# A change to a kernel

A Trainium2 kernel in raw Bass. Each change is traced through the code before it is run; then its result is given, and at the end why.

## The inputs

From the reference program:

~~~python
D_MODEL = 1024
BATCH = 1
SEQ = 1024
DEPTH = 1
PLE_DIM = 256
MIX_WIDTH = D_MODEL
POOL_WIDTH = MIX_WIDTH // 2
POOL_WINDOWS = (2, 4, 8, 16)
N_POOL_GROUPS = len(POOL_WINDOWS)
POOL_GROUP = POOL_WIDTH // N_POOL_GROUPS
HEAD_DIM = 64
ATTN_WIDTH = MIX_WIDTH - POOL_WIDTH
N_Q_HEADS = ATTN_WIDTH // HEAD_DIM
N_KV_HEADS = 2
GQA_GROUP = N_Q_HEADS // N_KV_HEADS
KV_WIDTH = N_KV_HEADS * HEAD_DIM
IN_WIDTH = POOL_WIDTH + ATTN_WIDTH + 2 * KV_WIDTH
WINDOW = 128
BLOCK = 128
D_FF = 4 * D_MODEL
LN_EPS = 1e-5
DEEPNORM_ALPHA = (2 * DEPTH) ** 0.25
DEEPNORM_BETA = (8 * DEPTH) ** -0.25
NEG_INF = -1e30
CHUNK = 64
N_PREV_CHUNKS = 8
BAND = (N_PREV_CHUNKS + 1) * CHUNK
H_A = 8
H_B = 8
W_A = H_A * HEAD_DIM
W_B = H_B * HEAD_DIM
W_MIX = W_A + W_B
W_IN = 3 * W_MIX
REL_CLIP = 128
SB_BLOCK = 128
D_FF_2 = 2816
CONV_WIDTH = 3
N_MOD = 6
EPS = 1e-6
_drawn_inputs = setup_inputs
def setup_inputs(seed=0):
    out = dict(first_inputs(seed))
    for name, value in second_inputs(seed + 1).items():
        if name != "x":
            out[name + "_2"] = value
    return out
def setup_inputs(seed=0):
    import zlib
    import numpy as np
    out = dict(_drawn_inputs(seed))
    spreads = {}
    factors = {'attn_sinks': 8.0, 'ln1_b': 2.676, 'b_ple_gate': 8.0, 'conv_b_2': 5.569}
    for name, (base, spread) in spreads.items():
        noise = np.random.default_rng([zlib.crc32(name.encode()), seed]).standard_normal(out[name].shape)
        drawn = base * np.exp(spread * noise) if base else spread * noise
        out[name] = __import__('jax').numpy.asarray(drawn.astype(out[name].dtype))
    for name, factor in factors.items():
        out[name] = (out[name] * factor).astype(out[name].dtype)
    return out
~~~

## The kernel

This version passes the check below. Parts that the changes do not touch are left out, as marked.

~~~python
import concourse.bass as bass
from concourse import mybir
from contextlib import ExitStack
F32 = mybir.dt.float32
F32R = mybir.dt.float32r
I32 = mybir.dt.int32
ALU = mybir.AluOpType
ACT = mybir.ActivationFunctionType
ds = bass.ds
P = 128
D = 1024
S = 1024
KT = D // P
RT = S // P
HB = 512
# ... lines 16 to 22 left out
WA = 5
BIG = 1e30
# ... lines 25 to 50 left out
        per = [at[0] - loads[0], at[1] - loads[1]]
# ... lines 52 to 58 left out
SEG = stream_table()
class Chain:
    def __init__(self, eng, sem):
        self.eng, self.sem, self.base, self.n, self.at = eng, sem, 0, 0, None
    def enter(self, i, per, first=0):
        self.base += self.n - first * per
        self.at, self.per, self.n = i, per, 0
    def leave(self, times):
        assert self.n == self.per, (self.n, self.per)
        self.base, self.at, self.n = self.base + times * self.per, None, 0
    def link(self, ins):
        ins.then_inc(self.sem, 1)
        self.n += 1
        if self.at is None:
            self.eng.wait_ge(self.sem, self.base + self.n)
        else:
            self.eng.wait_ge(self.sem, self.at * self.per + (self.base + self.n))
def build(nc, x, p, w_in, w_pool, pool_scale, attn_sinks, w_out, ln1_g, ln1_b, w_ff1, w_ff2,
# ... lines 77 to 83 left out
    with ctx:
        ctx.enter_context(nc.allow_non_contiguous_dma("per-feature vectors go to partitions"))
        def sem(name):
            return ctx.enter_context(nc.semaphore(name))
        top = [(nc.sbuf_base + 63) // 64 * 64]
# ... lines 89 to 92 left out
        def place(name, shape, dt, at):
            return nc.alloc_sbuf_tensor_at(name, shape, dt, offset=at)
        KB = 1024
        R_T = region(64 * KB)
        R_A = region(32 * KB)
        R_H = region(32 * KB)
        R_M = region(32 * KB)
        R_S = region(20 * KB)
        R_W = region(10 * KB)
        R_B = region(26 * KB + 64)
        def small(name, shape, dt=F32):
            n = 4
            for s_ in shape[1:]:
                n *= s_
            return place(name, shape, dt, region((n + 31) // 32 * 32))
# ... lines 108 to 114 left out
        rows2 = place("rows2", [P, RT, D], F32, R_H)
# ... lines 116 to 127 left out
        att2 = [qkv_set("2a", R_M, R_M + 8 * KB), qkv_set("2b", R_A, R_A + 8 * KB)]
# ... lines 129 to 161 left out
        d_hi = place("d_hi", [P, S], F32R, R_B + 16 * KB)
        d_lo = place("d_lo", [P, S], F32R, R_B + 20 * KB)
        pT1_hi = place("pT1_hi", [P, RT * 2 * P], F32R, R_B + 8 * KB)
        pT1_lo = place("pT1_lo", [P, RT * 2 * P], F32R, R_B + 16 * KB)
        logit1 = place("logit1", [P, 3, 2 * P + 4], F32, R_H)
        prob1 = place("prob1", [P, RING, 2 * P + 4], F32, R_H + 3200)
        NA = WA * P
# ... lines 169 to 176 stand in the diff
        wt_lo = place("wt_lo", [P, 2, HB], F32R, R_B + 18464)
        mix_gate = place("mix_gate", [P, D], F32, R_B + 22560)
        oa_junk = place("oa_junk", [P, HB], F32, R_B + 22560)
# ... lines 180 to 184 left out
        diag = place("diag", [P, 16, P], F32, R_S + 4 * KB)
        wt_hi = place("wt_hi", [P, 2, HB], F32R, R_A + 28 * KB)
        pw = place("pw", [P, 4, P], F32, R_H)
# ... lines 188 to 194 stand in the diff
        ones = small("ones", [P, P])
        modT = small("modT", [P, 48])
        b_ada = small("b_ada", [P, 48])
        c_col = small("c_col", [P, 8])
        c_act = small("c_act", [P, 8])
        pscale = small("pscale", [P, 4])
# ... lines 201 to 209 left out
        sink = small("sink", [P, 8])
# ... lines 211 to 218 left out
        rinv = small("rinv", [P, 16])
        mx = small("mx", [P, 16])
        nmx = small("nmx", [P, 16])
        den = small("den", [P, 16])
        sden = small("sden", [P, 16])
        eps = small("eps", [P, 2])
        ln_cols = small("ln_cols", [P, 32])
        wcnt_i = small("wcnt_i", [P, 16], I32)
        assert top[0] <= nc.sbuf_usable_end, top[0]
        pd = ctx.enter_context(nc.psum_tensor("pd", [P, 2, 2 * HB], F32))
        pt = ctx.enter_context(nc.psum_tensor("pt", [P, 4, HB], F32))
# ... lines 230 to 235 stand in the diff
        tile_done = sem("tile_done")
        m_rows = sem("m_rows")
        t_free = sem("t_free")
# ... lines 239 to 243 left out
        o_head = sem("o_head")
# ... lines 245 to 247 left out
        jb_lo = sem("jb_lo")
# ... lines 249 to 264 left out
        s_done = sem("s_done")
        nm_ready = sem("nm_ready")
        p_ready = sem("p_ready")
        pt_done = sem("pt_done")
        pt_hi_s = sem("pt_hi_s")
        pt_lo_s = sem("pt_lo_s")
        pv_done = sem("pv_done")
# ... lines 272 to 274 left out
        oc_hi = sem("oc_hi")
        oc_lo = sem("oc_lo")
        sink_e = sem("sink_e")
# ... lines 278 to 284 stand in the diff
        g_in = sem("g_in")
        o_done = sem("o_done")
        row_done = sem("row_done")
# ... lines 288 to 316 left out
        ss_done = sem("ss_done")
        sq_done = sem("sq_done")
# ... lines 319 to 327 stand in the diff
        b_w = sem("b_w")
        b_t = sem("b_t")
# ... lines 330 to 348 left out
        CH = {n: SEG[n]["chunk"] for n in SEG}
# ... lines 350 to 357 left out
        BSTEPS = [(hh, qt, c) for qt in range(8) for c in range(1 + (qt > 3)) for hh in range(2)]
        NB = len(BSTEPS)
        NS = 4 * NB
        def stick_step(z):
            hh, qt, c = BSTEPS[z % NB]
            nt = qt - 3 if c else min(qt + 1, 4)
            return z // NB, hh, qt, c, nt, 0 if c else qt + 1 - nt
        def half_of(z):
            pair, hh, qt = stick_step(z)[:3]
# ... lines 367 to 370 left out
        JOBS2 = [("V", 0), ("V", 1), ("Q", 0), ("Q", 1), ("K", 0), ("K", 1), ("T", 0), ("T", 1)]
        NJ1, NJ2, NL2 = len(JOBS1), len(JOBS2), 6
        def job_plan(jobs, before, steps, total):
            work = [(e, kind, half, k) for e, (kind, half) in enumerate(jobs) if kind != "T" for k in range(KT)]
            parts = [[] for _ in range(total)]
            rest = work[before:]
            for g, w in enumerate(rest):
                parts[g * steps // len(rest)].append(w)
            for e, (kind, half) in enumerate(jobs):
# ... lines 380 to 397 stand in the diff
            seg = SEG[name]
            u, slot, load, t = seg["rows"][c]
            def val(per, base):
                return base if i is None else i * per + base
# ... lines 402 to 408 left out
            else:
                T = TILE[name] + t
# ... lines 411 to 431 left out
        def _(sp):
# ... lines 433 to 482 left out
            for r in range(RT):
# ... lines 484 to 487 left out
                sp.dma_start(acc[:, r, :], x[r * P:(r + 1) * P, :]).then_inc(x_back[r], 16)
            for c in range(6, 8):
                out_unit(c)
            def ff_units(name, i, i0):
                m, t = 0, 0 if name == "ffa" else 3
                for c, (u, slot, _, _) in enumerate(SEG[name]["rows"]):
                    room(name, None if isinstance(i, int) else i, c)
                    sp.sem_inc(loads, 1)
                    if u == "S":
                        sp.dma_start(raw_k(slot, 0, 8), ff1_t[:, :, ds((i * 4 + (4 * i0 + t)) * P, P)])\
                            .then_inc(raw_in[slot], 16)
                        t += 1
                    else:
# ... lines 501 to 510 stand in the diff
                    sp.dma_start(raw_k(slot, 0, 8), gate_t[:, :, ds((i * 2 + c) * P, P)]).then_inc(raw_in[slot], 16)
                    sp.dma_start(raw_k(slot, 8, 10), ple_t[:, :, ds((i * 2 + c) * P, P)]).then_inc(raw_in[slot], 16)
            def in2_load(name, base, i, c):
                _, slot, _, _ = SEG[name]["rows"][c]
                room(name, i, c)
                at = (base + (c + 2) % 3 * 512) // P + c // 3
                sp.dma_start(raw_k(slot, 0, 8), in2_t[:, :, ds((i * 2 + at) * P, P)]).then_inc(raw_in[slot], 16)
            for i in range(SEG["in2a"]["n"]):
                for c in range(SEG["in2a"]["units"]):
                    if (i, c) == (0, 3):
                        sp.wait_ge(back_cp, KT)
                        for r in range(RT):
                            sp.dma_start(x_mid[r * P:(r + 1) * P, :], acc[:, r, :]).then_inc(mid_out, 16)
# ... lines 524 to 563 left out
        def _(pool):
            def split(name, i, c):
# ... lines 566 to 585 left out
                else:
                    T = TILE[name] + t
# ... lines 588 to 602 left out
                pool.tensor_tensor(hi.rearrange("p (k n) -> p k n", n=P), src.rearrange("p (k n) -> p k n", n=P),
                                   ones[:, :].unsqueeze(1).to_broadcast([P, nk, P]), ALU.mult).then_inc(split_hi, 1)
                pool.wait_ge(split_hi, val(seg["units"], g + 1))
                pool.tensor_tensor(lo, src, hi.bitcast(F32), ALU.subtract).then_inc(w_ready, 1)
            g_n = [0]
            def then(ins):
# ... lines 609 to 615 stand in the diff
            then(pool.memset(eps[:, 1:2], RMS_EPS))
            then(pool.iota(wcnt_i[:, :], pattern=[[1, 16]], base=1, channel_multiplier=0))
            then(pool.iota(bias1[:, 0, :].bitcast(I32), pattern=[[1, 2 * P]], base=-P, channel_multiplier=-1))
            pool.wait_ge(gsetup, g_n[0])
# ... lines 620 to 627 stand in the diff
            pool.sem_inc(base_consts, 1)
            split("in", None, 0)
# ... lines 630 to 635 left out
            then(pool.affine_select(out=bias1[:, :, :], in_=bias1[:, :, :], compare_op=ALU.is_ge, fill=-BIG,
                                    base=P, pattern=[[0, 8], [-1, 2 * P]], channel_multiplier=1))
            pool.wait_ge(gsetup, g_n[0])
            pool.affine_select(out=bias1[:, :, :], in_=bias1[:, :, :], compare_op=ALU.is_gt, fill=-BIG,
                               base=0, pattern=[[0, 8], [1, 2 * P]], channel_multiplier=-1).then_inc(consts, 1)
# ... lines 641 to 652 left out
        def _(pe):
            pe.wait_ge(base_consts, 1)
            def passes(out_ap, a_hi, a_lo, b_hi, b_lo, start, stop, check=False):
                pe.matmul(out_ap, a_hi, b_hi, start=start, stop=False, skip_group_check=check)
                pe.matmul(out_ap, a_hi, b_lo, start=False, stop=False, skip_group_check=check)
                return pe.matmul(out_ap, a_lo, b_hi, start=False, stop=stop, skip_group_check=check)
# ... lines 659 to 790 left out
            def jobs2(i, q, part):
                for e, kind, half, k in part:
                    if k == 0 or kind == "T":
                        if kind != "T" and half == 0:
                            pe.wait_ge(w_ready, i * 6 + (UN["in2a"] + 3 * q + e // 2 + 1))
                        if e in (2, 3):
                            pe.wait_ge(jb_hi, i * (2 * NJ2) + (4 * NJ1 + NJ2 * q + e - 1))
                        elif e < 2:
                            pe.wait_ge(jb_lo, i * (2 * NL2) + (4 * NJ1 + NL2 * q + e - 1))
                        else:
                            pe.wait_ge(jb_lo, i * (2 * NL2) + (4 * NJ1 + NL2 * q + e - 3))
                    if kind == "T":
                        for r in range(4):
                            last = pe.transpose(pd[:, 0, half * HB + r * P:half * HB + (r + 1) * P],
                                                v_cols[:, (4 * half + r) * P:(4 * half + r + 1) * P], ident[:, :])
                    else:
# ... lines 807 to 866 stand in the diff
                if t == 5:
                    pool_mix(3)
                elif 1 <= t <= 3:
# ... lines 870 to 876 left out
            def scores1(g):
                j, hh, qt, n = step1(g)
# ... lines 879 to 883 left out
                b, k0 = slice(64 * hh, 64 * hh + 64), (qt + 1 - n) * P
# ... lines 885 to 1090 left out
            for half in range(2):
                pe.wait_ge(jb_hi, 4 * NJ1 + (3 if half else 1))
                for k in range(KT):
                    alone("K", half, k)
            for half in range(2):
                pe.wait_ge(jb_lo, 4 * NJ1 + 3 + half)
                for r in range(4):
# ... lines 1098 to 1123 stand in the diff
                if z0:
                    pe.wait_ge(b_stick, z0)
                if z0 % NB == 0:
                    pe.wait_ge(jb_lo, 4 * NJ1 + NL2 * (4 + pair) + 4)
                k0 = kt0 * P
                o = [pd[:, 1, hh * HB:hh * HB + nt * P] for hh in range(2)]
# ... lines 1130 to 1136 left out
                if c == 0:
                    for hh in range(2):
                        pe.matmul(o[hh][:, (nt - 1) * P:nt * P], ident_r[:, :], drop_r[:, :], start=False, stop=True,
                                  skip_group_check=True).then_inc(b_s, 1)
# ... lines 1141 to 1275 left out
        def _(act):
# ... lines 1277 to 1312 left out
            for t in range(5):
                tile_out(0, 0, t, evac_att)
                if t:
                    act.wait_ge(pool_mm, t)
                    act.activation(ypool[:, t - 1, :], pt[:, 0:2, :].rearrange("p a b -> p (a b)"), ACT.Copy,
                                   scale=pscale[:, t - 1:t]).then_inc(pool_out, 1)
            tile_out(0, 0, 5, evac_att)
            def stick_weight_hi(ends, q):
                for e, kind, half in ends:
                    u = next_unit(q, e) if kind != "T" and half else None
                    if u is not None:
                        hi, _, src, landed, _ = stick_unit(u)
                        act.wait_ge(*landed)
                        if u == 17:
                            act.wait_ge(w_ready, UN["in2a"] + 17)
                        act.activation(hi, src, ACT.Copy).then_inc(split_hi, 1)
            def job_hi(i, n, kv, ends, q, q_slot=0):
                for e, kind, half in ends:
                    act.wait_ge(jb_done, i * (2 * NJ2) + (n + e + 1))
                    src = pd[:, q_slot if kind == "Q" else 0, half * HB:(half + 1) * HB]
                    cols = slice(half * HB, (half + 1) * HB)
                    if kind == "V":
                        act.activation(v_cols[:, cols], src, ACT.Copy).then_inc(jb_hi, 1)
                    elif kind == "T":
                        act.activation(kv["v"][:, 4 * half:4 * half + 4, 0, :, :],
                                       src.rearrange("p (r h c) -> p r h c", h=2, c=64), ACT.Copy).then_inc(jb_hi, 1)
                    elif kind == "Q":
# ... lines 1340 to 1372 stand in the diff
            def beside1(j, s):
                if j < 3:
                    job_hi(0, NJ1 * (j + 1), att1[(j + 1) % 2], ended(PLAN1[1][s]), None)
                elif s < 8 and s % 2 == 0:
                    if s == 0:
                        act.wait_ge(jb_done, 4 * NJ1)
                    act.activation(actT_hi[:, s // 2, :], ypool[:, s // 2, :], ACT.Copy).then_inc(yp_hi, 1)
                elif s in (8, 10, 12):
                    value_hi((s - 8) // 2)
            def exps1(g):
                n, s = step1(g)[3] * P, g % 16
                act.wait_ge(nm_ready, g + 1)
                if g >= RING:
                    act.wait_ge(pt_done, g + 1 - RING)
                act.activation(prob1[:, g % RING, 0:n + 1], logit1[:, g % 3, 0:n + 1], ACT.Exp,
                               bias=nmx[:, s:s + 1], accum_out=den[:, s:s + 1]).then_inc(p_ready, 1)
            def parts1(g):
                qt, n = step1(g)[2:]
# ... lines 1391 to 1394 left out
                c0 = (2 * qt + 1 - n) * P
# ... lines 1396 to 1412 left out
                if g >= 10 and g % 8 == 6:
                    evac1((g - 14) // 8, 1)
            value_hi(3)
# ... lines 1416 to 1421 stand in the diff
            def turned_rows(name, bs, cols):
                for b in bs:
                    job, kt = TPJ[name] + b, b % 8
# ... lines 1425 to 1430 left out
                    if b % 2:
                        act.activation(actT_hi[:, kt, b // 8 * HB:(b // 8 + 1) * HB], pt[:, job % 4, :], ACT.Identity,
                                       bias=bk, scale=gk).then_inc(tp_odd, 1)
            def norm_rows(name, base, cols):
                for r in range(RT):
                    std_of(base + r)
                    act.wait_ge(shift_rdy, base + r + 1)
                    act.activation(acc[:, r, :], acc[:, r, :], ACT.Identity, bias=nmx[:, r:r + 1],
                                   scale=rinv[:, r:r + 1]).then_inc(row_done, 1)
# ... lines 1440 to 1470 left out
            with act.Fori(0, 7) as i:
                ff_tiles(i)
            ff_tiles(7, True)
            weight_hi("gate", 0, 0)
            weight_hi("gate", 0, 1)
# ... lines 1476 to 1483 stand in the diff
                if c >= 2:
                    act.wait_ge(xt_ready, c - 1)
                act.activation(gate_s[:, c % 2, :], pd[:, c % 2, :], ACT.Sigmoid, bias=b_gate[:, c:c + 1])\
# ... lines 1487 to 1539 left out
            def last_root(half):
                act.wait_ge(sq_rows, half + 1)
                act.activation(rms[:, 4 * half:4 * half + 4], pd[:, 0, half * HB:half * HB + 4], ACT.Sqrt,
                               bias=eps[:, 1:2], scale=1.0 / D).then_inc(rms_rows, 1)
# ... lines 1544 to 1553 left out
            last_square(0)
            last_sig(1)
            act.sem_inc(t_free, 1)
# ... lines 1557 to 1583 stand in the diff
                act.wait_ge(b_s, z + 1)
                if z >= 2:
                    act.wait_ge(b_w, z - 1)
                act.activation(keep[:, z % 2, 0:n], x, ACT.Sigmoid, scale=-1.0).then_inc(b_keep, 1)
# ... lines 1588 to 1590 left out
            def turned_hi(z):
# ... lines 1592 to 1595 left out
                act.activation(wt_hi[:, z % 2, 0:n], pt[:, 2 + z % 2, 0:n], ACT.Copy).then_inc(b_wh, 1)
# ... lines 1597 to 1600 left out
            def mixed_hi(b, bank):
                job, half, kt = TPJ["o2"] + b, b // 4 % 2, b // 8 * 4 + b % 4
# ... lines 1603 to 1725 left out
        def _(dve):
# ... lines 1727 to 1773 left out
            def stick_weight_lo(ends, q):
                for e, kind, half in ends:
                    u = next_unit(q, e) if kind != "T" and half else None
                    if u is not None:
                        hi, lo, src, _, n = stick_unit(u)
                        dve.wait_ge(split_hi, n)
                        dve.tensor_tensor(lo, src, hi.bitcast(F32), ALU.subtract).then_inc(w_ready, 1)
            def job_lo(i, n, kv, ends, q, q_slot=0):
                for e, kind, half in ends:
                    if kind == "V":
                        continue
                    dve.wait_ge(jb_hi, i * (2 * NJ2) + (n + e + 1))
                    src = pd[:, q_slot if kind == "Q" else 0, half * HB:(half + 1) * HB]
                    cols = slice(half * HB, (half + 1) * HB)
                    if kind == "Q":
                        hi, lo = kv["q"]
                        dve.scalar_tensor_tensor(out=lo[:, cols], in0=src, scalar=QSCALE, in1=hi[:, cols].bitcast(F32),
                                                 op0=ALU.mult, op1=ALU.subtract).then_inc(jb_lo, 1)
                    elif kind == "K":
                        hi, lo = kv["k"]
                        dve.tensor_tensor(lo[:, cols], src, hi[:, cols].bitcast(F32), ALU.subtract).then_inc(jb_lo, 1)
                    else:
# ... lines 1796 to 1850 stand in the diff
                                  ALU.subtract).then_inc(oc_lo, 1)
            def beside1(j, s):
                if j < 3:
                    job_lo(0, NJ1 * (j + 1), att1[(j + 1) % 2], ended(PLAN1[1][s]), None)
                elif s < 8 and s % 2 == 0:
                    g = s // 2
                    dve.wait_ge(yp_hi, g + 1)
                    dve.tensor_tensor(actT_lo[:, g, :], ypool[:, g, :], actT_hi[:, g, :].bitcast(F32),
                                      ALU.subtract).then_inc(yp_lo, 1)
                elif s in (8, 10, 12):
                    value_lo((s - 8) // 2)
            def top1(g):
                j, hh, qt, n = step1(g)
# ... lines 1864 to 1960 left out
            def ada_step(i, k):
# ... lines 1962 to 1964 left out
                else:
                    dve.wait_ge(ada_used, i * 8 + (k + 2))
                    ins = dve.scalar_tensor_tensor(out=ada_acc[:, :], in0=ada_raw[:, k % 2, :],
# ... lines 1968 to 2083 left out
            row_diag(1)
            for n in range(1, 2 * KT + 1):
                if n < 2 * KT:
# ... lines 2087 to 2107 stand in the diff
                        pt[:, g % 2, :].rearrange("p (r c) -> p r c", c=P))
            def tails(z):
                pair, hh, qt, c, nt, kt0 = stick_step(z)
                f, n, c1 = hh, nt * P, S - (qt + 1 - kt0 - nt) * P
# ... lines 2112 to 2117 left out
                dve.tensor_tensor(w, w, tail[:, f % 2, c1 - n + 1:c1 + 1], ALU.mult).then_inc(b_w, 1)
# ... lines 2119 to 2243 left out
            def up_tiles(i, name, nh, first, f0, last=False):
                at = 0 if i is None else i
                per = 0 if i is None else 8
                for j in range(nh):
                    dve.wait_ge(x_used, at * per + (first + 2 * j))
                    for v in range(2):
# ... lines 2250 to 2257 left out
                        ins = dve.scalar_tensor_tensor(out=y[:, 2:S], in0=u[:, 0:S - 2], scalar=cw[:, 0, ds(f, 1)],
# ... lines 2259 to 2326 left out
~~~

## The check

Each version is built for the chip and then run in the instruction-level simulator with its race detector on. The run must end, and the outputs must be finite and agree with the reference within bounds. A version can fail by a data race, a semaphore race, a deadlock, NaN or inf, wrong values, a read of memory that it has not written, or a refusal by the build. The simulator fills memory that was never written with NaN and refuses most reads of bytes that still belong to an earlier tile.

## Change 1, to the kernel above

~~~diff
--- before.py
+++ after.py
@@ -169,8 +169,7 @@
         prob2 = place("prob2", [P, 2, NA], F32, R_B)
         pT2_hi = place("pT2_hi", [P, 2, NA], F32R, R_B + 5 * KB)
         pT2_lo = place("pT2_lo", [P, 2, NA], F32R, R_B + 10 * KB)
-        bias2 = place("bias2", [P, 2, NA], F32, R_B + 15 * KB)
-        bias_up = place("bias_up", [P, 2, NA], F32, R_B + 20 * KB)
+        bias2 = [place(f"bias2{b}", [P, 2, NA], F32, R_B + (15 + 5 * b) * KB) for b in range(2)]
         stick = place("stick", [P, 3, HB], F32, R_B)
         tail = place("tail", [P, 2, S + 4], F32, R_B + 6 * KB)
         keep = place("keep", [P, 2, HB], F32, R_B + 14368)
@@ -188,7 +187,6 @@
         pwr_hi = place("pwr_hi", [P, 4, P], F32R, R_H + 2 * KB)
         pwr_lo = place("pwr_lo", [P, 4, P], F32R, R_H + 4 * KB)
         ident = small("ident", [P, P])
-        flip = small("flip", [P, P])
         drop = small("drop", [P, P])
         ident_r = small("ident_r", [P, P], F32R)
         drop_r = small("drop_r", [P, P], F32R)
@@ -230,6 +228,7 @@
         x_mid = nc.dram_tensor("x_mid", [S, D], F32).ap()
         ptT = pt[:, 2:4, :].rearrange("p a b -> p (a b)")
         ext = nc.dram_tensor("rel_ext", [8, 768], F32)
+        rel_rows = nc.dram_tensor("rel_rows", [8, P, 768], F32)
         raw_in = [sem("raw_in0"), sem("raw_in1")]
         split_hi = sem("split_hi")
         w_ready = sem("w_ready")
@@ -278,7 +277,6 @@
         yp_hi = sem("yp_hi")
         yp_lo = sem("yp_lo")
         row_rd = sem("row_rd")
-        bias_cp = sem("bias_cp")
         gb_rows = sem("gb_rows")
         cv_done = sem("cv_done")
         silu_done = sem("silu_done")
@@ -319,9 +317,8 @@
         diag_rdy = sem("diag_rdy")
         bc_mm = sem("bc_mm")
         ext_in = sem("ext_in")
-        bias_in = sem("bias_in")
-        bias_mm = sem("bias_mm")
-        bias_rdy = sem("bias_rdy")
+        bias_in = [sem("bias_in0"), sem("bias_in1")]
+        rel_in = sem("rel_in")
         b_s = sem("b_s")
         b_keep = sem("b_keep")
         b_stick = sem("b_stick")
@@ -380,18 +377,18 @@
                 if kind == "T":
                     parts[total - 2 + half].append((e, kind, half, KT - 1))
             return work[:before], parts
-        def s_at(W, s):
-            return (s % 2) * HB if W * P <= HB else 0
-        def ahead(W):
-            return 2 if W * P <= HB else 1
         PLAN1 = job_plan(JOBS1, 0, 11, 16)
         N1 = 64
-        PLAN_A = job_plan(JOBS2, KT, 14, 16)
+        PLAN_A = job_plan(JOBS2, 0, 14, 16)
+        N2 = 64
         PLAN_B = job_plan(JOBS2, 0, 21, NB)
         ALONE = [("V", 0), ("Q", 0), ("V", 1), ("Q", 1), ("K", 0), ("K", 1), ("T", 0), ("T", 1)]
         def step1(g):
             j, s = g // 16, g % 16
             return j, s // 8, s % 8, min(s % 8, 1) + 1
+        def step2(z):
+            qt = z % 8
+            return z // 16, z // 8 % 2, qt, min(qt, WA - 1) + 1
         def ended(part):
             return [(e, kind, half) for e, kind, half, k in part if k == KT - 1]
         def unit_of(name, i, c):
@@ -501,10 +498,16 @@
                         sp.dma_start(raw[:, slot, 0:D], w_ff2[ds((i * 4 + (4 * i0 + m)) * P, P), :])\
                             .then_inc(raw_in[slot], 16)
                         m += 1
+            def rel_copies(h):
+                sp.dma_start(bass.AP(rel_rows, h * (P * 768), [[768, P], [1, 767]]),
+                             bass.AP(ext, h * 768, [[0, P], [1, 767]])).then_inc(rel_in, 16)
             ff_units("ffa", 0, 0)
+            sp.wait_ge(ext_in, 32)
             with sp.Fori(0, SEG["ff"]["n"]) as i:
                 ff_units("ff", i, 0)
+                rel_copies(i)
             ff_units("ffb", 0, SEG["ff"]["n"])
+            rel_copies(7)
             with sp.Fori(0, SEG["gate"]["n"]) as i:
                 for c, (u, slot, _, _) in enumerate(SEG["gate"]["rows"]):
                     room("gate", i, c)
@@ -609,7 +612,6 @@
                 g_n[0] += 1
                 ins.then_inc(gsetup, 1)
             then(pool.memset(ident[:, :], 0.0))
-            then(pool.memset(flip[:, :], 0.0))
             then(pool.memset(ones[:, :], 1.0))
             then(pool.memset(drop[:, :], 0.0))
             then(pool.memset(eps[:, 0:1], LN_EPS))
@@ -620,8 +622,6 @@
             then(pool.tensor_copy(bias1[:, 7, :], bias1[:, 0, :].bitcast(I32)))
             then(pool.affine_select(out=ident[:, :], in_=ident[:, :], compare_op=ALU.not_equal, fill=1.0,
                                     base=0, pattern=[[-1, P]], channel_multiplier=1))
-            then(pool.affine_select(out=flip[:, :], in_=flip[:, :], compare_op=ALU.not_equal, fill=1.0,
-                                    base=-(P - 1), pattern=[[1, P]], channel_multiplier=1))
             then(pool.affine_select(out=drop[:, :], in_=drop[:, :], compare_op=ALU.is_gt, fill=-BIG,
                                     base=0, pattern=[[-1, P]], channel_multiplier=1))
             pool.wait_ge(gsetup, g_n[0])
@@ -807,60 +807,6 @@
                         last = product(half, (3 * q + e // 2 + 1) % 2, half, k)
                     if k == KT - 1:
                         last.then_inc(jb_done, 1)
-            def soft_pair(W, prob, pT_hi, pT_lo, kv, st, i, per, pair, qk_ready, v_ready, before, beside):
-                (q_hi, q_lo), (k_hi, k_lo), v = kv["q"], kv["k"], kv["v"]
-                def scores(s):
-                    hh, qt = s // 8, s % 8
-                    n = min(qt, W - 1) + 1
-                    k0 = (qt - n + 1) * P
-                    if s >= ahead(W):
-                        pe.wait_ge(nm_ready, i * per + (st + s + 1 - ahead(W)))
-                    elif s == 0:
-                        qk_ready()
-                    b = slice(64 * hh, 64 * hh + 64)
-                    for c0 in range(0, n * P, HB):
-                        c1 = min(c0 + HB, n * P)
-                        last = passes(pd[:, 1, s_at(W, s) + c0:s_at(W, s) + c1], q_hi[b, qt * P:(qt + 1) * P],
-                                      q_lo[b, qt * P:(qt + 1) * P], k_hi[b, k0 + c0:k0 + c1],
-                                      k_lo[b, k0 + c0:k0 + c1], True, True)
-                    last.then_inc(s_done, 1)
-                def turn(s):
-                    pe.wait_ge(p_ready, i * per + (st + s + 1))
-                    if s >= ahead(W):
-                        pe.wait_ge(pt_lo_s, i * per + (st + s + 1 - ahead(W)))
-                    for j in range(min(s % 8, W - 1) + 1):
-                        last = pe.transpose(ptT[:, s_at(W, s) + j * P:s_at(W, s) + (j + 1) * P],
-                                            prob[:, s % 2, j * P:(j + 1) * P], ident[:, :])
-                    last.then_inc(pt_done, 1)
-                def outputs(s):
-                    hh, qt = s // 8, s % 8
-                    n = min(qt, W - 1) + 1
-                    if s == 0:
-                        v_ready()
-                        if st or pair:
-                            pe.wait_ge(o_done, i * 2 + pair)
-                    if s == 8:
-                        pe.wait_ge(o_head, i * 2 + (pair + 1))
-                    pe.wait_ge(pt_lo_s, i * per + (st + s + 1))
-                    o = pt[:, qt // 4, (qt % 4) * P:(qt % 4 + 1) * P]
-                    for j in range(n):
-                        kt = qt - n + 1 + j
-                        pe.matmul(o.rearrange("p (a b) -> p a b", b=64), pT_hi[:, s % 2, j * P:(j + 1) * P],
-                                  v[:, kt, :, hh, :],
-                                  start=j == 0, stop=False, skip_group_check=True)
-                        last = pe.matmul(o[:, 0:64], pT_lo[:, s % 2, j * P:(j + 1) * P], v[:, kt, 0, hh, :],
-                                         start=False, stop=j == n - 1, skip_group_check=True)
-                    last.then_inc(pv_done, 1)
-                scores(0)
-                before()
-                for s in range(16):
-                    if s + 1 < 16:
-                        scores(s + 1)
-                    beside(s)
-                    turn(s)
-                    if s:
-                        outputs(s - 1)
-                outputs(15)
             for t in range(6):
                 if t:
                     tile(0, 0, t, 0, t)
@@ -1098,26 +1044,53 @@
                     last = pe.transpose(pd[:, 0, half * HB + r * P:half * HB + (r + 1) * P],
                                         v_cols[:, (4 * half + r) * P:(4 * half + r + 1) * P], ident[:, :])
                 last.then_inc(jb_done, 1)
-            def bias_flip(i, pp):
-                pe.wait_ge(bias_in, i * 32 + (16 * pp + 16))
-                for hh in range(2):
-                    if hh:
-                        pe.wait_ge(bias_cp, i * 4 + (2 * pp + hh))
-                    for c0 in range(0, NA, HB):
-                        c1 = min(c0 + HB, NA)
-                        last = pe.matmul(pt[:, 2 + c0 // HB, 0:c1 - c0], flip[:, :], bias_up[:, hh, c0:c1],
-                                         start=True, stop=True)
-                    last.then_inc(bias_mm, 1)
-            def split_up_to(i, pp, n):
-                pe.wait_ge(jb_lo, i * (2 * NL2) + (4 * NJ1 + NL2 * pp + n))
-            with pe.Fori(0, 2) as i:
-                for pp in range(2):
-                    def before():
-                        jobs2(i, pp + 1, PLAN_A[0])
-                        bias_flip(i, pp)
-                    soft_pair(WA, prob2, pT2_hi, pT2_lo, att2[pp], 64 + 16 * pp, i, 32, 4 + pp,
-                              lambda: split_up_to(i, pp, 4), lambda: split_up_to(i, pp, 6),
-                              before, lambda s: jobs2(i, pp + 1, PLAN_A[1][s]))
+            def scores2(z):
+                pair, hh, qt, n = step2(z)
+                (q_hi, q_lo), (k_hi, k_lo) = att2[pair % 2]["q"], att2[pair % 2]["k"]
+                if z:
+                    pe.wait_ge(nm_ready, N1 + z)
+                if z % 16 == 0:
+                    pe.wait_ge(jb_lo, 4 * NJ1 + NL2 * pair + 4)
+                b, k0 = slice(64 * hh, 64 * hh + 64), (qt - n + 1) * P
+                for c0 in range(0, n * P, HB):
+                    c1 = min(c0 + HB, n * P)
+                    last = passes(pd[:, 1, c0:c1], q_hi[b, qt * P:(qt + 1) * P], q_lo[b, qt * P:(qt + 1) * P],
+                                  k_hi[b, k0 + c0:k0 + c1], k_lo[b, k0 + c0:k0 + c1], True, True)
+                last.then_inc(s_done, 1)
+            def turn2(z):
+                pe.wait_ge(p_ready, N1 + z + 1)
+                if z:
+                    pe.wait_ge(pt_lo_s, N1 + z)
+                for j in range(step2(z)[3]):
+                    last = pe.transpose(ptT[:, j * P:(j + 1) * P], prob2[:, z % 2, j * P:(j + 1) * P], ident[:, :])
+                last.then_inc(pt_done, 1)
+            def outputs2(z):
+                pair, hh, qt, n = step2(z)
+                v = att2[pair % 2]["v"]
+                if z % 16 == 0:
+                    pe.wait_ge(jb_lo, 4 * NJ1 + NL2 * pair + 6)
+                    pe.wait_ge(o_done, 4 + pair)
+                if z % 16 == 8:
+                    pe.wait_ge(o_head, 4 + pair + 1)
+                pe.wait_ge(pt_lo_s, N1 + z + 1)
+                o = pt[:, qt // 4, (qt % 4) * P:(qt % 4 + 1) * P]
+                for j in range(n):
+                    kt = qt - n + 1 + j
+                    pe.matmul(o.rearrange("p (a b) -> p a b", b=64), pT2_hi[:, z % 2, j * P:(j + 1) * P],
+                              v[:, kt, :, hh, :], start=j == 0, stop=False, skip_group_check=True)
+                    last = pe.matmul(o[:, 0:64], pT2_lo[:, z % 2, j * P:(j + 1) * P], v[:, kt, 0, hh, :],
+                                     start=False, stop=j == n - 1, skip_group_check=True)
+                last.then_inc(pv_done, 1)
+            scores2(0)
+            for z in range(N2 + 1):
+                if z < N2:
+                    jobs2(0, 1 + z // 16, PLAN_A[1][z % 16])
+                if z + 1 < N2:
+                    scores2(z + 1)
+                if z < N2:
+                    turn2(z)
+                if z:
+                    outputs2(z - 1)
             def scores3(z0):
                 pair, _, qt, c, nt, kt0 = stick_step(z0)
                 (q_hi, q_lo), (k_hi, k_lo) = att2[pair % 2]["q"], att2[pair % 2]["k"]
@@ -1340,33 +1313,6 @@
                         act.activation(kv["q"][0][:, cols], src, ACT.Copy, scale=QSCALE).then_inc(jb_hi, 1)
                     else:
                         act.activation(kv["k"][0][:, cols], src, ACT.Copy).then_inc(jb_hi, 1)
-            def soft_pair(prob, pT_hi, W, st, sinks, i, per, jobs):
-                def exps(s):
-                    n = (min(s % 8, W - 1) + 1) * P
-                    act.wait_ge(nm_ready, i * per + (st + s + 1))
-                    act.activation(prob[:, s % 2, 0:n], prob[:, s % 2, 0:n], ACT.Exp, bias=nmx[:, s:s + 1],
-                                   accum_out=den[:, s:s + 1]).then_inc(p_ready, 1)
-                def parts(s):
-                    n = (min(s % 8, W - 1) + 1) * P
-                    act.wait_ge(pt_done, i * per + (st + s + 1))
-                    if s >= 2:
-                        act.wait_ge(pv_done, i * per + (st + s - 1))
-                    act.activation(pT_hi[:, s % 2, 0:n], ptT[:, s_at(W, s):s_at(W, s) + n], ACT.Copy).then_inc(pt_hi_s, 1)
-                def sink_exps(hh):
-                    if sinks is not None:
-                        h = sinks + 4 * hh
-                        act.activation(sden[:, 8 * hh:8 * hh + 8], nmx[:, 8 * hh:8 * hh + 8], ACT.Exp,
-                                       bias=sink[:, h:h + 1]).then_inc(sink_e, 1)
-                for s in range(16):
-                    exps(s)
-                    if s:
-                        parts(s - 1)
-                        jobs(s - 1)
-                    if s == 8:
-                        sink_exps(0)
-                parts(15)
-                jobs(15)
-                sink_exps(1)
             def value_hi(j):
                 act.wait_ge(o_evac, 4 * j + 4)
                 act.activation(actT_hi[:, 4 + j, :], o1T[:, j, :], ACT.Copy).then_inc(oc_hi, 1)
@@ -1416,6 +1362,8 @@
             act.sem_inc(t_free, 4)
             act.dma_start(row_a[:, :], spread(ln1_g, 0, D)).then_inc(gb_in, 16)
             act.dma_start(row_b[:, :], spread(ln1_b, 0, D)).then_inc(gb_in, 16)
+            act.dma_start(ext.ap()[:, 511:767], rel_rev[:, 0:256]).then_inc(ext_in, 16)
+            act.dma_start(ext.ap()[:, 0:511].unsqueeze(2), bass.AP(rel_rev.tensor, 0, [[257, 8], [0, 511], [1, 1]])).then_inc(ext_in, 16)
             def std_of(n):
                 act.wait_ge(stat_in, n + 1)
                 act.activation(std[:, n % 2:n % 2 + 1], mv2[:, n % 2, 1:2], ACT.Sqrt, bias=eps[:, 0:1]).then_inc(std_done, 1)
@@ -1476,8 +1424,6 @@
             norm_rows("h2", 8, 16)
             act.wait_ge(m_rows, 80)
             act.dma_start(p_rows[:, :, :], p.rearrange("(r q) n -> q r n", q=P)).then_inc(p_in, 16)
-            act.dma_start(ext.ap()[:, 511:767], rel_rev[:, 0:256]).then_inc(ext_in, 16)
-            act.dma_start(ext.ap()[:, 0:511].unsqueeze(2), bass.AP(rel_rev.tensor, 0, [[257, 8], [0, 511], [1, 1]])).then_inc(ext_in, 16)
             tp_plain("p", range(4), lambda b: hid_hi[:, b % 2, (b // 2) * HB:(b // 2 + 1) * HB])
             def gate_sig(c):
                 act.wait_ge(tile_done, TILE["gate"] + c + 1)
@@ -1557,27 +1503,42 @@
             last_root(0)
             last_square(1)
             last_root(1)
+            act.wait_ge(rel_in, 16 * 8)
+            for pair in range(2):
+                act.dma_start(bias2[pair][:, :, :], bass.AP(rel_rows, 2 * pair * (P * 768) + P - 1,
+                                                            [[767, P], [P * 768, 2], [1, NA]])).then_inc(bias_in[pair % 2], 16)
             back_copy(6)
             for n in range(2 * KT):
                 mod_cols_of(n)
                 if n == 1:
                     back_copy(7)
-            act.wait_ge(ext_in, 32)
             act.wait_ge(mid_out, 16 * RT)
             job_hi(0, 4 * NJ1, att2[0], [(e, kind, half) for e, (kind, half) in enumerate(ALONE)], "alone", 1)
-            with act.Fori(0, 2) as i:
-                for pp in range(2):
-                    def jobs(part):
-                        job_hi(i, 4 * NJ1 + NJ2 * (pp + 1), att2[(pp + 1) % 2], ended(part), pp + 1)
-                    act.wait_ge(o_done, i * 2 + (4 + pp))
-                    act.dma_start(bias_up[:, :, :], bass.AP(ext, i * (4 * 768) + 2 * pp * 768,
-                                                            [[1, P], [768, 2], [1, NA]])).then_inc(bias_in, 16)
-                    jobs(PLAN_A[0])
-                    for hh in range(2):
-                        act.wait_ge(bias_mm, i * 4 + (2 * pp + hh + 1))
-                        act.activation(bias2[:, hh, :], pt[:, 2:4, :].rearrange("p a b -> p (a b)")[:, 0:NA],
-                                       ACT.Copy).then_inc(bias_cp, 1)
-                    soft_pair(prob2, pT2_hi, WA, 64 + 16 * pp, None, i, 32, lambda s: jobs(PLAN_A[1][s]))
+            def bias_load(pair):
+                act.dma_start(bias2[pair % 2][:, :, :], bass.AP(rel_rows, 2 * pair * (P * 768) + P - 1,
+                                                                [[767, P], [P * 768, 2], [1, NA]])).then_inc(bias_in[pair % 2], 16)
+            def exps2(z):
+                s, n = z % 16, step2(z)[3] * P
+                act.wait_ge(nm_ready, N1 + z + 1)
+                act.activation(prob2[:, z % 2, 0:n], prob2[:, z % 2, 0:n], ACT.Exp, bias=nmx[:, s:s + 1],
+                               accum_out=den[:, s:s + 1]).then_inc(p_ready, 1)
+            def parts2(z):
+                n = step2(z)[3] * P
+                act.wait_ge(pt_done, N1 + z + 1)
+                if z >= 2:
+                    act.wait_ge(pv_done, N1 + z - 1)
+                act.activation(pT2_hi[:, z % 2, 0:n], ptT[:, 0:n], ACT.Copy).then_inc(pt_hi_s, 1)
+            for z in range(N2 + 1):
+                if z:
+                    parts2(z - 1)
+                if z < N2:
+                    exps2(z)
+                    if z % 16 == 1 and 16 < z < 48:
+                        bias_load(z // 16 + 1)
+                if z:
+                    q, part = 1 + (z - 1) // 16, ended(PLAN_A[1][(z - 1) % 16])
+                    job_hi(0, 4 * NJ1 + NJ2 * q, att2[q % 2], part, q)
+                    stick_weight_hi(part, q)
             def signs(z):
                 n = stick_step(z)[4] * P
                 x = pd[:, 1, z % 2 * HB:z % 2 * HB + n]
@@ -1796,55 +1757,6 @@
                         v = kv["v"][:, 4 * half:4 * half + 4, :, :, :]
                         dve.tensor_tensor(v[:, :, 1, :, :], src.rearrange("p (r h c) -> p r h c", h=2, c=64),
                                           v[:, :, 0, :, :].bitcast(F32), ALU.subtract).then_inc(jb_lo, 1)
-            def soft_pair(prob, pT_hi, pT_lo, W, bias_ap, st, sinks, o_out, i, per, jobs):
-                def top(s):
-                    n = (min(s % 8, W - 1) + 1) * P
-                    dve.wait_ge(s_done, i * per + (st + s + 1))
-                    if s >= 2:
-                        dve.wait_ge(pt_done, i * per + (st + s - 1))
-                    dve.memset(nmx[:, s:s + 1], 0.0)
-                    link(dve.tensor_tensor_reduce(out=prob[:, s % 2, 0:n], in0=pd[:, 1, s_at(W, s):s_at(W, s) + n],
-                                                  in1=bias_ap(s // 8)[:, W * P - n:W * P], scale=1.0,
-                                                  scalar=-3e38, op0=ALU.add, op1=ALU.max,
-                                                  accum_out=mx[:, s:s + 1]))
-                    if sinks is None:
-                        dve.tensor_scalar(nmx[:, s:s + 1], mx[:, s:s + 1], -1.0, None, ALU.mult)\
-                            .then_inc(nm_ready, 1)
-                    else:
-                        h = sinks + 4 * (s // 8)
-                        dve.tensor_scalar(nmx[:, s:s + 1], mx[:, s:s + 1], sink[:, h:h + 1], -1.0,
-                                          ALU.max, ALU.mult).then_inc(nm_ready, 1)
-                def low(s):
-                    n = (min(s % 8, W - 1) + 1) * P
-                    dve.wait_ge(pt_hi_s, i * per + (st + s + 1))
-                    dve.tensor_tensor(pT_lo[:, s % 2, 0:n], ptT[:, s_at(W, s):s_at(W, s) + n], pT_hi[:, s % 2, 0:n].bitcast(F32),
-                                      ALU.subtract).then_inc(pt_lo_s, 1)
-                def head_out(hh):
-                    dve.wait_ge(pv_done, i * per + (st + 8 * hh + 8))
-                    c = slice(8 * hh, 8 * hh + 8)
-                    if sinks is not None:
-                        dve.wait_ge(sink_e, 2 * sinks + hh + 1)
-                        link(dve.tensor_tensor(den[:, c], den[:, c], sden[:, c], ALU.add))
-                    link(dve.reciprocal(rinv[:, c], den[:, c]))
-                    o = pt[:, 0:2, :].rearrange("p a (b n) -> p (a b) n", n=P)
-                    link(dve.tensor_copy(o_out(hh), o[:, :, 0:64]))
-                    link(dve.tensor_tensor(o_out(hh), o_out(hh), o[:, :, 64:P], ALU.add))
-                    if hh == 0:
-                        dve.sem_inc(o_head, 1)
-                    last = dve.tensor_tensor(o_out(hh), o_out(hh),
-                                             rinv[:, c].unsqueeze(2).to_broadcast([P, 8, 64]), ALU.mult)
-                    if hh == 1:
-                        last.then_inc(o_done, 1)
-                for s in range(16):
-                    top(s)
-                    if s == 9:
-                        head_out(0)
-                    if s:
-                        low(s - 1)
-                        jobs(s - 1)
-                low(15)
-                jobs(15)
-                head_out(1)
             def value_lo(j):
                 dve.wait_ge(oc_hi, j + 1)
                 dve.tensor_tensor(actT_lo[:, 4 + j, :], o1T[:, j, :], actT_hi[:, 4 + j, :].bitcast(F32),
@@ -2087,21 +1999,57 @@
                     scale_cols(n)
                 mod_rest(n - 1)
             dve.sem_inc(x_used, 8)
-            def rows_of(i, col):
-                return rows2[:, :, ds(i * 256 + col, 64)]
             job_lo(0, 4 * NJ1, att2[0], [(e, kind, half) for e, (kind, half) in enumerate(ALONE)], "alone", 1)
-            with dve.Fori(0, 2) as i:
-                ch.enter(i, 2 * (16 + 2 * 3))
-                for pp in range(2):
-                    dve.wait_ge(bias_cp, i * 4 + (2 * pp + 2))
-                    dve.memset(bias2[0:64, :, 576:640], -BIG).then_inc(bias_rdy, 1)
-                    dve.memset(bias2[64:128, :, 0:64], -BIG).then_inc(bias_rdy, 1)
-                    dve.wait_ge(bias_rdy, i * 4 + (2 * pp + 2))
-                    soft_pair(prob2, pT2_hi, pT2_lo, WA, lambda hh: bias2[:, hh, :], 64 + 16 * pp, None,
-                              lambda hh: rows_of(i, (2 * pp + hh) * 64), i, 32,
-                              lambda s: job_lo(i, 4 * NJ1 + NJ2 * (pp + 1), att2[(pp + 1) % 2],
-                                               ended(PLAN_A[1][s]), pp + 1))
-            ch.leave(2)
+            def mask_bias(pair):
+                dve.wait_ge(bias_in[pair % 2], 16 * (pair // 2 + 1))
+                dve.memset(bias2[pair % 2][0:64, :, 576:640], -BIG)
+                link(dve.memset(bias2[pair % 2][64:128, :, 0:64], -BIG))
+            def top2(z):
+                pair, hh, _, n = step2(z)
+                s, n = z % 16, n * P
+                dve.wait_ge(s_done, N1 + z + 1)
+                if z >= 2:
+                    dve.wait_ge(pt_done, N1 + z - 1)
+                dve.memset(nmx[:, s:s + 1], 0.0)
+                link(dve.tensor_tensor_reduce(out=prob2[:, z % 2, 0:n], in0=pd[:, 1, 0:n],
+                                              in1=bias2[pair % 2][:, hh, NA - n:NA], scale=1.0,
+                                              scalar=-3e38, op0=ALU.add, op1=ALU.max,
+                                              accum_out=mx[:, s:s + 1]))
+                dve.tensor_scalar(nmx[:, s:s + 1], mx[:, s:s + 1], -1.0, None, ALU.mult).then_inc(nm_ready, 1)
+            def low2(z):
+                n = step2(z)[3] * P
+                dve.wait_ge(pt_hi_s, N1 + z + 1)
+                dve.tensor_tensor(pT2_lo[:, z % 2, 0:n], ptT[:, 0:n], pT2_hi[:, z % 2, 0:n].bitcast(F32),
+                                  ALU.subtract).then_inc(pt_lo_s, 1)
+            def head_out(g):
+                dve.wait_ge(pv_done, N1 + 8 * g + 8)
+                c = slice(8 * (g % 2), 8 * (g % 2) + 8)
+                o_out = rows2[:, :, 64 * g:64 * g + 64]
+                link(dve.reciprocal(rinv[:, c], den[:, c]))
+                o = pt[:, 0:2, :].rearrange("p a (b n) -> p (a b) n", n=P)
+                link(dve.tensor_copy(o_out, o[:, :, 0:64]))
+                link(dve.tensor_tensor(o_out, o_out, o[:, :, 64:P], ALU.add))
+                if g < 7:
+                    dve.sem_inc(o_done if g % 2 else o_head, 1)
+                last = dve.tensor_tensor(o_out, o_out, rinv[:, c].unsqueeze(2).to_broadcast([P, 8, 64]), ALU.mult)
+                if g == 7:
+                    last.then_inc(o_done, 1)
+                else:
+                    link(last)
+            mask_bias(0)
+            mask_bias(1)
+            for z in range(N2 + 2):
+                if z < N2:
+                    top2(z)
+                if 1 <= z <= N2:
+                    low2(z - 1)
+                    q, part = 1 + (z - 1) // 16, ended(PLAN_A[1][(z - 1) % 16])
+                    job_lo(0, 4 * NJ1 + NJ2 * q, att2[q % 2], part, q)
+                    stick_weight_lo(part, q)
+                if z >= 9 and (z - 9) % 8 == 0:
+                    head_out((z - 9) // 8)
+                if z in (28, 44):
+                    mask_bias(z // 16 + 1)
             def rows3_of(g):
                 head, hf = g // 4 * 2 + g % 2, g // 2 % 2
                 return (rows2[:, 4 * hf:4 * hf + 4, HB + 64 * head:HB + 64 * head + 64],
~~~

### Trace

1. The diff, hunk by hunk.
 - `bias2` becomes two tiles at R_B+15 KB and R_B+20 KB; `bias_up` and `flip` go.
 - DRAM `rel_rows` [8,128,768] is new; `bias_in` becomes a pair, `rel_in` is new, `bias_cp/bias_mm/bias_rdy` go.
 - `PLAN_A` puts all 48 products into parts; `step2`, `N2 = 64` are new.
 - SP gains `rel_copies` and a wait on `ext_in`; Pool loses `flip`.
 - PE, ACT and DVE replace `soft_pair` in a `Fori` by an unrolled pipeline over z = 0..63.
 - ACT writes `ext` earlier and loads `bias2` for pairs 0 and 1 after `last_root(1)`.

2. Are the bias values the same? Before, `bias_up[p,j] = ext[h,p+j]`, and `flip` gave row p the value `ext[h,127-p+j]`. Now the load starts at `P-1` with partition step 767, so p reads flat 768p + (127-p) + j, row p, column 127-p+j. For p=0 columns are 127..766; for p=127 they are 0..639. `rel_copies` writes columns 0..766 of each row from `ext`, whose columns 0:511 and 511:767 are both written. Column 767 is never read. Heads are 2*pair+hh, as before. Equal, and every byte has a writer.

3. Are the DRAM hops ordered? The two `ext` DMAs add 16 each to `ext_in`; SP waits for 32. `rel_copies(i)` runs in the `ff` loop. `ff_units` begins at tile 0 in ffa and 3 later, with 32 tiles and ACT's own `Fori(0, 7)`, so there are seven trips plus head 7: eight DMAs, 128 on `rel_in`. ACT waits `16 * 8`, the full total, so the Trainium skill's warning on DMAs sharing a semaphore (DMA page: only the full count means that all landed) is met.

4. Can SP's new wait hang? ACT issues the `ext` DMAs after `value_hi(3)`, before the norm rows. SP by its new wait has issued the out units and `ffa`, and with them all needed by ACT up to that point. ACT does not need a later load to reach those DMAs; no cycle in the printed lines.

5. Is R_B+15..25 KB free when pairs 0 and 1 load? Overlapping names are `pT1_lo`, `d_hi`, `d_lo`, `keep`, `wt_lo`, `mix_gate`, `oa_junk`. `pT1_lo` belongs to the first attention; `keep` and `wt_lo` to the stick phase. The old `bias_up` and `bias2` held the same bytes, so `mix_gate` cannot be live across the middle phase. The uses of `d_hi`, `d_lo` and `oa_junk` are left out. ACT's `last_root(1)` waits `sq_rows >= 2`, which follows the first block's feed-forward and the final squares. No printed line shows a later reader; this remains the main residual risk.

6. Later bias loads. ACT's `16 < z < 48` with `z % 16 == 1` gives z=17 (pair 2) and z=33 (pair 3). `exps2(17)` waits `nm_ready` 64+18, so top2(17), hence top2(15), the last reader of `bias2[0]`, is done. At 33 the same covers top2(31) on `bias2[1]`. DVE masks at z=28 with `bias_in[0]` >= 32 and z=44 with `bias_in[1]` >= 32; first uses are top2(32) and top2(48). The second DMA on each semaphore issues long after its 16 was waited for.

7. Does the unlinked first memset in `mask_bias` matter? The second is linked on the same engine; the Trainium skill calls the VectorE queue strict FIFO, and its read-after-write warning asks for a semaphore or an intervening op. Both memsets precede the linked completion before any top2.

8. Softmax slots. Trip z=0: scores2(0) waits `jb_lo` 4*NJ1+4; top2(0) after `s_done` 65; exps2(0) after `nm_ready` 65; turn2(0) after `p_ready` 65. Middle, z=20: scores2(21) waits `nm_ready` 85, so top2(20) has read pd[:,1]; turn2(20) waits `pt_lo_s` 84, so pt banks 2-3 are drained; parts2(19) waits `pv_done` 82, so outputs2(17), last on slot 1, is done; top2(20) waits `pt_done` 83, so turn2(18) has read prob2 slot 0. z=64: parts2(63), low2(63), outputs2(63); z=65: head_out(7). All slots close.

9. Does head output deadlock? outputs2(8) at PE trip 9 waits `o_head` 5, from head_out(0) at DVE z=9. That needs `pv_done` 72: outputs2(7), PE trip 8. DVE's earlier work in z=9 is top2(9), whose scores came in trip 8, and low2(8), whose turn came in trip 8. outputs2(16) at trip 17 waits `o_done` 5, from head_out(1) at z=17, likewise. For g=6 `o_head` reaches 8, and g=7 attaches the last `o_done`. The signal follows a linked add that has read pt banks 0-1.

10. Job schedule with `before = 0`. Item g falls in part g*14//48: V0 ends in part 2, V1 in 4, Q0 in 6, Q1 and K0's start in 9, K0's end in 11, K1's end in 13, T0/T1 in 14/15. ACT and DVE drain part s in trip s+1, needing only PE trip s. K0 in part 9 needs Q0's low half from part 6; K1 starts in part 11 and needs Q1 from part 9; V0 of the next set in part 0 needs `jb_lo` 6q-1, T0 of part 14, drained in trip 15; V1 in part 2 needs T1. scores2(16) in trip 15 needs K1, drained in trip 14. outputs2(16) in trip 17 needs T1, drained in trip 16. No wait points at its own part.

11. Set reuse: q = pair+1 writes `att2[q%2]`, last read by outputs2(16*pair-1) in PE trip 16*pair. Q, K and T drains come in later parts, gated by PE's in-order `jb_done`. Products of V go to `v_cols`. The weight index 3q+e//2 with q=1..4 matches the old i*6+3*(pp+1).

12. `stick_weight_hi/lo` now run with q = 1..4. Is a unit split twice? `next_unit` is left out. The guard `if u == 17` waits for the first 17 units, fitting a first ACT unit of 17 = 3*5+2, two after q=5's first; for q up to 4 the last would be 16. The printed lines support no extra split.

13. DVE's chain outside `Fori` has `at` None, so `link` waits base+n; a later `enter` adds n. `nmx`, `den`, `rinv` columns: exps2(z-16) ended before top2(z) by `p_ready` and `pt_done`; head_out(g) precedes top2(8g+10), while den's next use is z=8g+16. Closed.

14. Forecast: the schedule's counts, slots and waits close. The riskiest new access is the early `bias2` load over R_B, held by `rel_in` and by ACT's wait in `last_root(1)`; the left-out users keep some doubt. A pass is expected.

Verdict before the run: it passes the check (chance of passing: 75 in 100).

### Result

The version passed the check. It also gave the right result on a Trainium2 chip.

## Why change 1 passed

A near version produced NaN or inf:

~~~text
NonfiniteError: rel_ext has 128 nan elements, 0.13020833333333331%
~~~

From that version to this one:

~~~diff
--- before.py
+++ after.py
@@ -318,5 +318,5 @@
         bc_mm = sem("bc_mm")
         ext_in = sem("ext_in")
-        bias_in = sem("bias_in")
+        bias_in = [sem("bias_in0"), sem("bias_in1")]
         rel_in = sem("rel_in")
         b_s = sem("b_s")
@@ -500,6 +500,6 @@
                         m += 1
             def rel_copies(h):
-                sp.dma_start(bass.AP(rel_rows, h * (P * 768), [[768, P], [1, 768]]),
-                             bass.AP(ext, h * 768, [[0, P], [1, 768]])).then_inc(rel_in, 16)
+                sp.dma_start(bass.AP(rel_rows, h * (P * 768), [[768, P], [1, 767]]),
+                             bass.AP(ext, h * 768, [[0, P], [1, 767]])).then_inc(rel_in, 16)
             ff_units("ffa", 0, 0)
             sp.wait_ge(ext_in, 32)
@@ -1507,5 +1507,5 @@
             for pair in range(2):
                 act.dma_start(bias2[pair][:, :, :], bass.AP(rel_rows, 2 * pair * (P * 768) + P - 1,
-                                                            [[767, P], [P * 768, 2], [1, NA]])).then_inc(bias_in, 16)
+                                                            [[767, P], [P * 768, 2], [1, NA]])).then_inc(bias_in[pair % 2], 16)
             back_copy(6)
             for n in range(2 * KT):
@@ -1517,5 +1517,5 @@
             def bias_load(pair):
                 act.dma_start(bias2[pair % 2][:, :, :], bass.AP(rel_rows, 2 * pair * (P * 768) + P - 1,
-                                                                [[767, P], [P * 768, 2], [1, NA]])).then_inc(bias_in, 16)
+                                                                [[767, P], [P * 768, 2], [1, NA]])).then_inc(bias_in[pair % 2], 16)
             def exps2(z):
                 s, n = z % 16, step2(z)[3] * P
@@ -2002,5 +2002,5 @@
             job_lo(0, 4 * NJ1, att2[0], [(e, kind, half) for e, (kind, half) in enumerate(ALONE)], "alone", 1)
             def mask_bias(pair):
-                dve.wait_ge(bias_in, 16 * (pair + 1))
+                dve.wait_ge(bias_in[pair % 2], 16 * (pair // 2 + 1))
                 dve.memset(bias2[pair % 2][0:64, :, 576:640], -BIG)
                 link(dve.memset(bias2[pair % 2][64:128, :, 0:64], -BIG))
@@ -2030,8 +2030,11 @@
                 link(dve.tensor_copy(o_out, o[:, :, 0:64]))
                 link(dve.tensor_tensor(o_out, o_out, o[:, :, 64:P], ALU.add))
-                dve.sem_inc(o_done if g % 2 else o_head, 1)
+                if g < 7:
+                    dve.sem_inc(o_done if g % 2 else o_head, 1)
                 last = dve.tensor_tensor(o_out, o_out, rinv[:, c].unsqueeze(2).to_broadcast([P, 8, 64]), ALU.mult)
                 if g == 7:
                     last.then_inc(o_done, 1)
+                else:
+                    link(last)
             mask_bias(0)
             mask_bias(1)
~~~

The easiest place to break is the copy of `ext` into `rel_rows`. The two loads of `ext` write columns 511 to 766 (`[:, 511:767]`) and 0 to 510 (`[:, 0:511]`), so column 767 of each row is never written. In this version `rel_copies` uses `[1, 767]` on both sides and leaves that column alone. The skewed load stays inside: row p reads columns 127-p to 766-p, at most 766, with `[767, P]` and `NA` = 640.

The near version copied `[1, 768]`, column 767 included, with `[0, P]` repeating the row. The message, `rel_ext has 128 nan elements`, names the source `ext`: one head's read meets its single unwritten element 128 times, and 128 of 128*768 = 98304 is the printed 0.1302 per cent. The rule comes from the check: memory never written holds NaN, and a DMA source with it is refused, although no later load reads the column.

The near version also shared one `bias_in` between two loads in flight and signalled `o_done` twice for the last head. Its run stopped earlier, so those faults are not run. Here `bias_in` is a pair, and `if g < 7` removes the second signal.

The trace in hindsight. The forecast was right. Step 2 decided it: columns 0 to 766 are written, 767 is neither copied nor read. Step 6 covers the split `bias_in`, step 9 the single last `o_done`. Step 10's counts hold: "V0 ends in part 2, V1 in 4": item 7 gives 7*14//48 = 2 and item 15 gives 4, so those hold; "Q0's low half from part 6" holds (23*14//48 = 6), and so does "Q1 and K0's start in 9": item 32 gives 32*14//48 = 9, and Q1's last, item 31, also 9. Step 5's list of overlapping names is incomplete: `pT1_hi` starts at R_B + 8 KB and is 8 KB long, so it shares the bytes from 15 to 16 KB with `bias2[0]`; like `pT1_lo` it belongs to the first attention, so the step's conclusion does not change. Step 5 (left-out users of R_B) and step 12 (`next_unit`) rested on unseen lines; the result settles both for this run.

To carry over. When a DMA copies whole padded rows of a DRAM scratch tensor, compare its column count with the columns that the earlier writes cover, even if no later load reads the padding.
